# A change to a kernel

A Trainium2 kernel in Tile. Each change is traced through the code before it is run; then its result is given, and at the end why.

## The inputs

From the reference program:

~~~python
D_MODEL = 1024
BATCH = 1
SEQ = 1024
DEPTH = 1
D_MIX = D_MODEL
D_CONV = D_MIX // 2
CONV_GROUPS = 8
D_GLA = D_MIX - D_CONV
GLA_HEADS = 4
HEAD_V = D_GLA // GLA_HEADS
HEAD_K = HEAD_V // 2
D_GLA_K = GLA_HEADS * HEAD_K
GATE_RANK = 16
GATE_NORMALIZER = 16.0
CHUNK = 64
D_FF = 2816
CONV_WIDTH = 3
EPS = 1e-6
SPLIT_SIZES = (D_CONV, D_CONV, D_CONV,
               D_GLA_K, D_GLA_K, D_GLA, D_GLA,
               GATE_RANK, GATE_RANK)
D_IN = sum(SPLIT_SIZES)
N_MIXERS = 2
RMS_EPS = 1e-6
MLA_HEADS = 8
QK_NOPE_DIM = 128
QK_ROPE_DIM = 64
V_HEAD_DIM = 128
Q_LORA_RANK = 384
KV_LORA_RANK = 256
ROPE_THETA = 10000.0
Q_BLOCK = 128
MLA_WIDTH = MLA_HEADS * V_HEAD_DIM
MLA_QK_DIM = QK_NOPE_DIM + QK_ROPE_DIM
MLA_IN_WIDTH = Q_LORA_RANK + KV_LORA_RANK + QK_ROPE_DIM + MLA_WIDTH
HYENA_WIDTH = D_MODEL
HYENA_ORDER = 2
SHORT_CONV = 3
POS_EMB_DIM = 33
POS_BANDS = (POS_EMB_DIM - 1) // 2
FILTER_HIDDEN = 64
N_DIRS = 2
DECAY_TARGET = 1e-2
FAST_DECAY_PCT = 0.3
def setup_inputs(seed=0):
    out = dict(first_inputs(seed))
    for name, value in second_inputs(seed + 1).items():
        if name != "x":
            out[name + "_2"] = value
    return out
def setup_inputs(seed=0):
    import zlib
    import numpy as np
    out = dict(_drawn_inputs(seed))
    spreads = {}
    factors = {'gate_bias_fwd': 4.613,
     'gate_bias_bwd': 4.299,
     'l0_norm_2': 8.0,
     'l0_q_norm_2': 8.0,
     'l0_kv_norm_2': 8.0,
     'final_norm_2': 5.9}
    for name, (base, spread) in spreads.items():
        noise = np.random.default_rng([zlib.crc32(name.encode()), seed]).standard_normal(out[name].shape)
        drawn = base * np.exp(spread * noise) if base else spread * noise
        out[name] = jnp.asarray(drawn.astype(out[name].dtype))
    for name, factor in factors.items():
        out[name] = (out[name] * factor).astype(out[name].dtype)
    return out
~~~

## The kernel

This version passes the check below.

~~~python
import math
from contextlib import ExitStack
import concourse.bass as bass
import concourse.tile as tile
from concourse import mybir
from concourse.masks import make_identity
from concourse._compat import with_exitstack
F32 = mybir.dt.float32
F32R = mybir.dt.float32r
I32 = mybir.dt.int32
AF = mybir.ActivationFunctionType
ALU = mybir.AluOpType
AX = mybir.AxisListType
PSUM = bass.MemoryType.PSUM
DRAM = bass.MemoryType.DRAM
P = 128
L = 1024
D = 1024
NB = L // P
KT = D // P
D_CONV = 512
GLA_HEADS = 4
DK = 64
DV = 128
CHUNK = 64
NCH = L // CHUNK
D_FF = 2816
FF_T = D_FF // P
EPS = 1e-6
HEADS = 8
NOPE = 128
ROPE = 64
VD = 128
Q_RANK = 384
KV_RANK = 256
QT = Q_RANK // P
KVT = KV_RANK // P
SCALE = (NOPE + ROPE) ** -0.5
OFF_GB, OFF_GC, OFF_GV = 0, 512, 1024
OFF_Q, OFF_K, OFF_V, OFF_GO, OFF_LR = 1536, 1792, 2048, 2560, 3072
UNITS = ((0, 1, 2), (3, 4, 5), (6, 7))
class Block:
    def __init__(self, tc, a):
        self.tc, self.nc, self.a = tc, tc.nc, a
    def pool(self, ctx, name, bufs=1, **kw):
        return ctx.enter_context(self.tc.tile_pool(name=name, bufs=bufs, reuse_waits="tile", **kw))
    def psum(self, name="ps"):
        return self.ps.tile([P, 1024], F32, tag="ps", name=name)
    def bank(self, tag, name, bufs=None):
        return self.ps.tile([P, 512], F32, tag=tag, name=name, bufs=bufs)
    def split(self, src, hi, lo, scale=None):
        nc = self.nc
        if scale is None:
            return (nc.scalar.copy(hi, src).ins,
                    nc.vector.tensor_tensor(lo, src, hi.bitcast(F32), ALU.subtract).ins)
        else:
            nc.scalar.activation(hi, src, AF.Copy, scale=scale)
            nc.vector.scalar_tensor_tensor(lo, src, scale, hi.bitcast(F32), ALU.mult, ALU.subtract)
    def mm3(self, out, lh, ll, rh, rl, start, stop):
        mm = self.nc.tensor.matmul
        mm(out, lh, rh, start=start, stop=False)
        mm(out, lh, rl, start=False, stop=False)
        mm(out, ll, rh, start=False, stop=stop)
    def mean(self, ss, n, more=None, w=1):
        nc = self.nc
        ms = self.small.tile([P, 8], F32, tag="ms", name="ms")
        if more is None:
            nc.vector.tensor_scalar(ms[:, :w], ss, 1.0 / n, EPS, ALU.mult, ALU.add)
        else:
            nc.vector.scalar_tensor_tensor(ms[:, :w], ss, 1.0 / n, more[:, :w], ALU.mult, ALU.add)
        return ms
    def power(self, ms, w=1):
        r = self.small.tile([P, 8], F32, tag="rstd", name="rstd")
        self.nc.gpsimd.tensor_tensor(r[:, :w], ms[:, :w], self.mhalf[:, :w], ALU.pow)
        return r
    def rstd(self, ss, n, w=1):
        return self.power(self.mean(ss, n, w=w), w)
    def sumsq(self, src, junk):
        ss = self.small.tile([P, 1], F32, tag="ss", name="ss")
        self.nc.scalar.activation(junk, src, AF.Square, accum_out=ss)
        return ss
    def rows(self, *srcs):
        held = []
        def get():
            held.extend(self.row(s) for s in srcs if len(held) < len(srcs))
            return held
        return get
    def row(self, src, tag="grow", bufs=2):
        g = self.pp.tile([P, src.shape[-1]], F32, tag=tag, name="grow", bufs=bufs)
        self.nc.sync.dma_start(g, src.partition_broadcast(P))
        return g
    def weight(self, src, kt, m, view=None, out=None):
        nc = self.nc
        v = lambda t: t[:, :kt * m].rearrange("p (k m) -> p k m", k=kt)
        raw = v(self.wp.tile([P, 1024], F32, tag="wr", name="wr"))
        if view is None:
            nc.sync.dma_start(raw, src.rearrange("(k p) m -> p k m", p=P))
        else:
            for k in range(kt):
                nc.sync.dma_start(view(raw[:, k]), src[k])
        hi, lo = out or [v(self.wp.tile([P, 1024], F32R, tag=tag, name=tag)) for tag in ("wh", "wl")]
        self.split(raw, hi, lo)
        return hi, lo
    def cm_half(self, ps, w, j, m=P):
        for k in range(KT):
            self.mm3(ps[:m], w[0][:, k], w[1][:, k], self.xh[j][:, k], self.xl[j][:, k], k == 0, k == KT - 1)
    def chan_major(self, src, m=P):
        w = self.weight(src, KT, m)
        ps = self.psum("ps_cm")
        for j in range(2):
            self.cm_half(ps[:, j * 512:(j + 1) * 512], w, j, m)
        return ps
    def norm(self, xb, g, hn):
        r = self.rstd(self.sumsq(xb, hn), D)
        return self.nc.vector.scalar_tensor_tensor(hn, xb, r[:, :1], g, ALU.mult, ALU.mult)
    def to_x(self, hn, b):
        ps = self.psum("ps_t")
        for k in range(KT):
            self.nc.tensor.transpose(ps[:, k * P:(k + 1) * P], hn[:, k * P:(k + 1) * P], self.ident)
        s = slice((b % 4) * P, (b % 4 + 1) * P)
        return self.split(ps.rearrange("p (k t) -> p k t", k=KT), self.xh[b // 4][:, :, s], self.xl[b // 4][:, :, s])
    def drain(self, n=None):
        while self.pending and n != 0:
            self.pending.pop(0)()
            n = None if n is None else n - 1
    def stream(self, ks, fetch, mult, post, name):
        seq = [(u, x) for u in range(len(UNITS)) for x in range(len(ks))]
        ahead = 2
        ops = {f: fetch(UNITS[f[0]], ks[f[1]]) for f in seq[:ahead]}
        at = 0
        for u, unit in enumerate(UNITS):
            x = 0
            while x < len(ks):
                n = ahead if x == 0 else 1
                for f in seq[at + ahead:at + ahead + n]:
                    if f not in ops:
                        ops[f] = fetch(UNITS[f[0]], ks[f[1]])
                if x == 0:
                    self.drain(len(UNITS[u - 1]) if u else 0)
                    ps = [self.psum(name) for _ in unit]
                for i in range(len(unit)):
                    for y in range(x, x + n):
                        mult(ps[i], ops[u, y], i, unit[i], y == 0, y == len(ks) - 1)
                x, at = x + n, at + n
                self.drain(1)
            self.drain()
            steps = [post(b, p_) for b, p_ in zip(unit, ps)]
            self.pending = [f for fs in zip(*steps) for f in fs]
    def outproj(self, act, w, order, post):
        def fetch(unit, k):
            n = len(unit) * P
            raw = self.sp.tile([P, 3 * P], F32, tag="ar", name="ar", bufs=3)[:, :n]
            self.nc.sync.dma_start(raw, act[k * P:(k + 1) * P, unit[0] * P:unit[0] * P + n])
            ah = self.pp.tile([P, 3 * P], F32R, tag="ah", name="ah", bufs=3)
            al = self.pp.tile([P, 3 * P], F32R, tag="al", name="al", bufs=3)
            self.split(raw, ah[:, :n], al[:, :n])
            return (ah, al) + tuple(t[:, 0] for t in w(k))
        def mult(ps, ops, i, b, first, last):
            ah, al, wh, wl = ops
            s = slice(i * P, (i + 1) * P)
            for j in range(2):
                c = slice(j * 512, (j + 1) * 512)
                self.mm3(ps[:, c], ah[:, s], al[:, s], wh[:, c], wl[:, c], first, last)
        self.stream(order, fetch, mult, post, "ps_o")
    def setup(self):
        nc, c, a = self.nc, self.const, self.a
        self.ident = c.tile([P, P], F32, name="ident")
        make_identity(nc, self.ident)
        self.identr = c.tile([P, P], F32R, name="identr")
        nc.vector.tensor_copy(self.identr, self.ident)
        self.mhalf = c.tile([P, 8], F32, name="mhalf")
        nc.vector.memset(self.mhalf, -0.5)
    def columns(self):
        nc, c, a = self.nc, self.const, self.a
        rows = self.pp.tile([P, 2, P], F32, tag="rows", name="rows")
        nc.vector.memset(rows, 0.0)
        nc.sync.dma_start(rows[:88, 0], a["conv_ffn"][0, 0:2].rearrange("w (t p) -> (w t) p", p=P))
        nc.sync.dma_start(rows[88:100, 0], a["conv_a"][0].rearrange("w (t p) -> (w t) p", p=P))
        nc.sync.dma_start(rows[100:104, 0, :DK], a["gate_bias_fwd"].rearrange("o (h p) -> (o h) p", p=DK))
        nc.sync.dma_start(rows[100:104, 0, DK:], a["gate_bias_bwd"].rearrange("o (h p) -> (o h) p", p=DK))
        nc.sync.dma_start(rows[104:105, 0], a["gla_head_norm"])
        nc.sync.dma_start(rows[:44, 1], a["conv_ffn"][0, 2:3].rearrange("w (t p) -> (w t) p", p=P))
        ps = self.psum("ps_cols")
        for i in range(2):
            nc.tensor.transpose(ps[:, i * P:(i + 1) * P], rows[:, i], self.ident)
        cols = c.tile([P, 2 * P], F32, name="cols")
        nc.vector.tensor_copy(cols, ps[:, :2 * P])
        cf = lambda w, t: cols[:, w * 44 + t:w * 44 + t + 1] if w < 2 else cols[:, P + t:P + t + 1]
        self.conv_ffn = cf
        self.conv_a = lambda w, t: cols[:, 88 + w * 4 + t:88 + w * 4 + t + 1]
        self.gate_bias = lambda h: cols[:, 100 + h:101 + h]
        self.head_norm = cols[:, 104:105]
    def mixer_in(self):
        nc, tc, a = self.nc, self.tc, self.a
        with ExitStack() as ctx:
            pp = self.pp = self.pool(ctx, "p0")
            self.ps = self.pool(ctx, "ps0", bufs=2, space=PSUM)
            xs, hs = {}, {}
            def load(b):
                xs[b] = pp.tile([P, D], F32, tag="xb", name="xb", bufs=4)
                nc.sync.dma_start(xs[b], a["x"][0, b * P:(b + 1) * P])
            def norm(b):
                hs[b] = pp.tile([P, D], F32, tag="hn", name="hn", bufs=2)
                return self.norm(xs[b], g, hs[b])
            load(0)
            wv = pp.tile([P, KT, 512], F32, name="wv")
            wvh = pp.tile([P, KT, 512], F32R, name="wvh")
            wvl = pp.tile([P, KT, 512], F32R, name="wvl")
            src = a["w_in"][0].rearrange("(k p) c -> p k c", p=P)[:, :, OFF_V:OFF_V + 512]
            g = self.row(a["norm_mix_pre"][0], bufs=1)
            for k in range(0, KT, 2):
                nc.sync.dma_start(wv[:, k:k + 2], src[:, k:k + 2])
            load(1)
            after = norm(0).ins,
            for n in range(2):
                with ExitStack() as c:
                    for i in after:
                        c.enter_context(tc.issue_after(i))
                    for k in range(n * 4, n * 4 + 4):
                        self.split(wv[:, k], wvh[:, k], wvl[:, k])
                if n == 0:
                    after = self.to_x(hs[0], 0)
            for b in range(NB):
                if b + 2 < NB:
                    load(b + 2)
                if b + 1 < NB:
                    norm(b + 1)
                    self.to_x(hs[b + 1], b + 1)
                ps = self.bank("v", "ps_v")
                s = slice((b % 4) * P, (b % 4 + 1) * P)
                for k in range(KT):
                    self.mm3(ps, self.xh[b // 4][:, k, s], self.xl[b // 4][:, k, s], wvh[:, k], wvl[:, k], k == 0, k == KT - 1)
                nc.scalar.copy(self.vt[:, b], ps)
            self.columns()
    def mixer(self):
        nc, tc, a = self.nc, self.tc, self.a
        w_in = a["w_in"][0]
        vt = self.vt
        with ExitStack() as ctx:
            pp = self.pp = self.pool(ctx, "p1")
            self.ps = self.pool(ctx, "ps1", bufs=3, space=PSUM)
            def gbank(name):
                return self.ps.tile([P, 512], F32, tag="g", name=name, bufs=5)
            def halves(off, m=P):
                w = self.weight(w_in[:, off:off + m], KT, m)
                for j in range(2):
                    ps = self.bank("cm", "ps_cm")
                    self.cm_half(ps, w, j, m)
                    yield j, slice(j * 512, (j + 1) * 512), ps
            lr3 = pp.tile([96, L], F32R, tag="lr3", name="lr3")
            raw = self.wp.tile([P, 1024], F32, tag="wr", name="wr")[:, :KT * 32].rearrange("p (k m) -> p k m", k=KT)
            nc.sync.dma_start(raw, w_in[:, OFF_LR:OFF_LR + 32].rearrange("(k p) m -> p k m", p=P))
            whl = self.wp.tile([P, 1024], F32R, tag="wh", name="wh")[:, :KT * 64].rearrange("p (k m) -> p k m", k=KT)
            self.split(raw, whl[:, :, :32], whl[:, :, 32:])
            for j in range(2):
                c = slice(j * 512, (j + 1) * 512)
                ps = self.bank("cm", "ps_cm")
                for k in range(KT):
                    for x in (self.xh, self.xl):
                        nc.tensor.matmul(ps[:64], whl[:, k], x[j][:, k], start=x is self.xh and k == 0,
                                         stop=x is self.xl and k == KT - 1)
                lr = pp.tile([32, 512], F32, tag="sc", name="lr", bufs=2)
                nc.scalar.copy(lr, ps[32:64])
                nc.vector.tensor_tensor(lr, ps[:32], lr, ALU.add)
                nc.scalar.copy(lr3[0:32, c], lr)
                nc.vector.tensor_tensor(lr3[32:64, c], lr, lr3[0:32, c].bitcast(F32), ALU.subtract)
                nc.scalar.copy(lr3[64:96, c], lr)
            graw = pp.tile([32, 512], F32, tag="sc", name="graw", bufs=2)
            nc.vector.memset(graw, 0.0)
            gv = graw.rearrange("r (h e d) -> r h e d", h=GLA_HEADS, e=2)
            nc.sync.dma_start(gv[0:16, :, 0], a["gate_up_fwd"][0].rearrange("r (h d) -> r h d", h=GLA_HEADS))
            nc.sync.dma_start(gv[16:32, :, 1], a["gate_up_bwd"][0].rearrange("r (h d) -> r h d", h=GLA_HEADS))
            g3 = pp.tile([96, 512], F32R, tag="g3", name="g3")
            nc.scalar.copy(g3[0:32], graw)
            nc.scalar.copy(g3[32:64], graw)
            nc.vector.tensor_tensor(g3[64:96], graw, g3[0:32].bitcast(F32), ALU.subtract)
            ones = pp.tile([P, 2, CHUNK], F32, name="ones")
            nc.gpsimd.memset(ones, 1.0)
            for e, sgn in enumerate((1, -1)):
                for r in (slice(0, 64), slice(64, P)):
                    nc.gpsimd.affine_select(out=ones[r, e], in_=ones[r, e], pattern=[[sgn, CHUNK]], compare_op=ALU.is_ge,
                                            fill=0.0, base=0, channel_multiplier=-sgn)
            mask = pp.tile([P, 2, CHUNK], I32, name="mask")
            nc.vector.tensor_copy(mask, ones)
            smask = pp.tile([P, NCH, CHUNK], F32, name="smask")
            nc.vector.memset(smask, 1.0)
            nc.vector.memset(smask[:64, :, 0:1], 0.0)
            nc.vector.memset(smask[64:, :, CHUNK - 1:CHUNK], 0.0)
            sm = smask.rearrange("p c i -> p (c i)")
            sz = pp.tile([P, 2, 4, CHUNK], F32, name="sz")
            nc.gpsimd.memset(sz, 0.0)
            dd = {}
            def evac(nm, t, off, func, scale=1.0):
                d = dd[nm, t] = self.dram.tile([P, L], F32, name=f"{nm}d{t}")
                for j, c, ps in halves(off + t * P):
                    ev = pp.tile([P, 512], F32, tag="ev", name="ev", bufs=2)
                    nc.scalar.activation(ev, ps, func, scale=scale)
                    nc.sync.dma_start(d[:, c], ev)
            def qk(t):
                evac("q", t, OFF_Q, AF.Copy, DK ** -0.5)
                evac("k", t, OFF_K, AF.Copy)
            def conv(t):
                gc = pp.tile([P, L], F32, tag="cv", name="cv")
                for j, c, ps in halves(OFF_GC + t * P):
                    nc.scalar.copy(gc[:, c], ps)
                for j, c, ps in halves(OFF_GV + t * P):
                    nc.vector.tensor_tensor(gc[:, c], ps, gc[:, c], ALU.mult)
                acc = pp.tile([P, L], F32, tag="ca", name="ca")
                nc.scalar.activation(acc, gc, AF.Copy, scale=self.conv_a(1, t))
                nc.vector.scalar_tensor_tensor(acc[:, 1:], gc[:, :-1], self.conv_a(0, t), acc[:, 1:], ALU.mult, ALU.add)
                nc.vector.scalar_tensor_tensor(acc[:, :-1], gc[:, 1:], self.conv_a(2, t), acc[:, :-1], ALU.mult, ALU.add)
                for j, c, ps in halves(OFF_GB + t * P):
                    ev = pp.tile([P, 512], F32, tag="ev", name="ev", bufs=2)
                    nc.vector.tensor_tensor(ev, ps, acc[:, c], ALU.mult)
                    nc.sync.dma_start(self.y1[t * P:(t + 1) * P, c], ev)
            c3 = lambda t: t.rearrange("p (c i) -> p c i", c=NCH)
            half = [slice(0, 512), slice(512, 1024)]
            def front(h):
                t1 = pp.tile([P, L], F32, tag="t1", name="t1")
                la = pp.tile([P, L], F32, tag="la", name="la")
                for c in half:
                    ps = gbank("ps_g")
                    nc.tensor.matmul(ps, g3[:, h * P:(h + 1) * P], lr3[:, c], start=True, stop=True)
                    nc.scalar.activation(t1[:, c], ps, AF.Abs, bias=self.gate_bias(h))
                    nc.vector.tensor_scalar(la[:, c], ps, self.gate_bias(h), 0.0, ALU.add, ALU.min)
                nc.scalar.activation(t1, t1, AF.Exp, scale=-1.0)
                nc.scalar.activation(t1, t1, AF.Ln, bias=1.0)
                nc.vector.tensor_tensor(la, la, t1, ALU.subtract)
                cum = pp.tile([P, L], F32, tag="t1", name="cum")
                nc.vector.tensor_tensor_scan(cum[:64], sm[:64], la[:64], 0.0, ALU.mult, ALU.add)
                nc.vector.tensor_tensor_scan(cum[64:, ::-1], sm[64:, ::-1], la[64:, ::-1], 0.0, ALU.mult, ALU.add)
                e1 = pp.tile([P, L], F32, tag="e1", name="e1", bufs=2)
                e2 = pp.tile([P, L], F32, tag="e2", name="e2")
                e3 = pp.tile([P, L], F32, tag="la", name="e3")
                dec = self.small.tile([P, NCH], F32, tag="dec", name="dec", bufs=2)
                cc = c3(cum)
                lf, lb = cc[:64, :, CHUNK - 1:CHUNK], cc[64:, :, 0:1]
                iv = 1.0 / 16.0
                nc.vector.tensor_tensor(c3(e3)[:64], lf.to_broadcast([64, NCH, CHUNK]), cc[:64], ALU.subtract)
                nc.vector.tensor_tensor(c3(e3)[64:], lb.to_broadcast([64, NCH, CHUNK]), cc[64:], ALU.subtract)
                nc.scalar.activation(e3, e3, AF.Exp, scale=iv)
                nc.scalar.activation(e2, cum, AF.Exp, scale=-iv)
                nc.scalar.activation(e1, cum, AF.Exp, scale=iv)
                nc.scalar.activation(dec[:64].rearrange("p (c o) -> p c o", o=1), lf, AF.Exp, scale=iv)
                nc.scalar.activation(dec[64:].rearrange("p (c o) -> p c o", o=1), lb, AF.Exp, scale=iv)
                qk2 = []
                r = slice((h % 2) * 64, (h % 2 + 1) * 64)
                for nm in ("q", "k"):
                    t = pp.tile([P, L], F32, tag=nm + "2", name=nm + "2")
                    nc.sync.dma_start(t[:64], dd[nm, h // 2][r])
                    nc.sync.dma_start(t[64:], dd[nm, h // 2][r])
                    qk2.append(t)
                q2, k2 = qk2
                nc.vector.tensor_tensor(e3, e3, k2, ALU.mult)
                nc.vector.tensor_tensor(e2, e2, k2, ALU.mult)
                nc.vector.tensor_tensor(e1, e1, q2, ALU.mult)
                return e1, e2, e3, dec
            def states(h, qin, kin, kout, dec):
                hv = slice(h * DV, (h + 1) * DV)
                kt = pp.tile([P, NB, P], F32, tag="kt", name="kt")
                kv = pp.tile([P, NCH, DV], F32, tag="kv", name="kv")
                kv4 = kv.rearrange("p (b e) d -> p b e d", e=2)
                for g in (0, 1):
                    ps = gbank("ps_kt")
                    for b in range(4):
                        nc.tensor.transpose(ps[:, b * P:(b + 1) * P], kout[:, (g * 4 + b) * P:(g * 4 + b + 1) * P], self.ident)
                    nc.scalar.copy(kt[:, g * 4:g * 4 + 4].rearrange("p b d -> p (b d)"), ps)
                sc = []
                for g in (0, 1):
                    pkv = [gbank("ps_kv") for _ in range(2)]
                    for b in range(4):
                        for e in (0, 1):
                            r = slice(e * 64, (e + 1) * 64)
                            nc.tensor.matmul(pkv[e][:, b * DV:(b + 1) * DV], kt[r, g * 4 + b], vt[r, g * 4 + b, hv], start=True, stop=True)
                    for e in (0, 1):
                        nc.scalar.copy(kv4[:, g * 4:g * 4 + 4, e], pkv[e].rearrange("p (b d) -> p b d", b=4))
                    for e in (0, 1):
                        ps = gbank("ps_s")[:, :4 * CHUNK].rearrange("p (b i) -> p b i", b=4)
                        r = slice(e * 64, (e + 1) * 64)
                        for c in range(8):
                            s = slice((g * 8 + c) * CHUNK, (g * 8 + c + 1) * CHUNK)
                            nc.tensor.matmul(ps[(c % 2) * 64:(c % 2 + 1) * 64, c // 2], kin[r, s], qin[r, s], start=True, stop=True)
                        nc.vector.copy_predicated(sz[:, e], mask[:, e:e + 1].to_broadcast([P, 4, CHUNK]), ps)
                    t = pp.tile([P, 4, CHUNK], F32, tag="sc", name="sc", bufs=2)
                    nc.vector.tensor_tensor(t, sz[:, 0], sz[:, 1], ALU.add)
                    sc.append(t)
                st = pp.tile([P, NCH, DV], F32, tag="st", name="st")
                nc.gpsimd.memset(st[:64, 0], 0.0)
                nc.gpsimd.memset(st[64:, NCH - 1], 0.0)
                for i in range(NCH - 1):
                    for lo, c, n in ((0, i, i + 1), (64, NCH - 1 - i, NCH - 2 - i)):
                        r = slice(lo, lo + 64)
                        nc.vector.scalar_tensor_tensor(st[r, n], st[r, c], dec[r, c:c + 1], kv[r, c], ALU.mult, ALU.add)
                return sc, st
            def outputs(h, qin, sc, st):
                hv = slice(h * DV, (h + 1) * DV)
                on = pp.tile([P, NB, DV], F32, tag="kt", name="on")
                for g in (0, 1):
                    po = gbank("ps_og")
                    for i in range(8):
                        r = slice((i % 2) * 64, (i % 2 + 1) * 64)
                        nc.tensor.matmul(po[r, (i // 2) * DV:(i // 2 + 1) * DV], sc[g][r, i // 2], vt[r, g * 4 + i // 2, hv],
                                         start=i < 2, stop=False, skip_group_check=True)
                    for i in range(8):
                        r, c = slice((i % 2) * 64, (i % 2 + 1) * 64), g * 8 + i
                        nc.tensor.matmul(po[r, (i // 2) * DV:(i // 2 + 1) * DV], qin[:, c * CHUNK:(c + 1) * CHUNK], st[:, c],
                                         start=False, stop=True, skip_group_check=True)
                    o = on[:, g * 4:g * 4 + 4]
                    nc.scalar.activation(o.rearrange("p b d -> p (b d)"), po, AF.Square)
                    ss = self.small.tile([P, 4], F32, tag="ss8", name="ss8", bufs=2)
                    nc.vector.reduce_sum(ss, o, axis=AX.X)
                    r4 = self.rstd(ss, DV, 4)
                    nc.vector.tensor_tensor(o, po.rearrange("p (b d) -> p b d", b=4),
                                            r4[:, :4].rearrange("p (b o) -> p b o", o=1).to_broadcast([P, 4, DV]), ALU.mult)
                for g in (0, 1):
                    ps = gbank("ps_ot")
                    for b in range(4):
                        nc.tensor.transpose(ps[:, b * P:(b + 1) * P], on[:, g * 4 + b], self.ident)
                    c = half[g]
                    sg = pp.tile([P, 512], F32, tag="sg", name="sg", bufs=1)
                    nc.sync.dma_start(sg, dd["go", h][:, c])
                    nc.vector.scalar_tensor_tensor(sg, ps, self.head_norm, sg, ALU.mult, ALU.mult)
                    nc.sync.dma_start(self.y1[D_CONV + h * P:D_CONV + (h + 1) * P, c], sg)
            go = lambda t: evac("go", t, OFF_GO, AF.Silu)
            qk(0)
            f = front(0)
            qk(1)
            go(0)
            go(1)
            go(2)
            go(3)
            for h in range(GLA_HEADS):
                with tc.high_priority():
                    sc, st = states(h, *f)
                    qin = f[0]
                    if h + 1 < GLA_HEADS:
                        f = front(h + 1)
                    outputs(h, qin, sc, st)
                conv(h)
    def residual(self, b, ps, x_in, x_out, rows):
        nc = self.nc
        g_post, g_pre = rows()
        t = self.tp.tile([P, D], F32, tag="t", name="t", bufs=3)
        xr = self.pp.tile([P, D], F32, tag="xr", name="xr", bufs=3)
        def scale():
            nc.sync.dma_start(xr, x_in[b * P:(b + 1) * P])
            r = self.rstd(self.sumsq(ps, t), D)
            nc.vector.scalar_tensor_tensor(t, ps, r[:, :1], g_post, ALU.mult, ALU.mult)
        def add():
            nc.vector.tensor_tensor(xr, t, xr, ALU.add)
            nc.sync.dma_start(x_out[b * P:(b + 1) * P], xr)
            self.norm(xr, g_pre, t)
        return scale, add, lambda: self.to_x(t, b)
    def conv_mlp(self):
        nc, a = self.nc, self.a
        w_up = a["w_up"][0]
        for i in range(FF_T):
            tiles = (i, FF_T + i)
            ws, pss = [], []
            for t in tiles:
                ws.append(self.weight(w_up[:, t * P:(t + 1) * P], KT, P))
                if i:
                    pss.append(self.psum("ps_cm"))
                    for j in range(2):
                        self.cm_half(pss[-1][:, j * 512:(j + 1) * 512], ws[-1], j)
            if not i:
                self.drain(2)
                pss = [self.psum("ps_cm") for _ in tiles]
                for j in range(2):
                    for w, ps in zip(ws, pss):
                        self.cm_half(ps[:, j * 512:(j + 1) * 512], w, j)
                    self.drain()
            acc = []
            for t, ps in zip(tiles, pss):
                y = self.pp.tile([P, L], F32, tag="yc", name="yc", bufs=6)
                nc.scalar.activation(y, ps, AF.Copy, scale=self.conv_ffn(1, t))
                nc.vector.scalar_tensor_tensor(y[:, 1:], ps[:, :-1], self.conv_ffn(0, t), y[:, 1:], ALU.mult, ALU.add)
                nc.vector.scalar_tensor_tensor(y[:, :-1], ps[:, 1:], self.conv_ffn(2, t), y[:, :-1], ALU.mult, ALU.add)
                acc.append(y)
            nc.scalar.activation(acc[0], acc[0], AF.Silu)
            nc.vector.tensor_tensor(acc[1], acc[0], acc[1], ALU.mult)
            nc.sync.dma_start(self.gd[i * P:(i + 1) * P], acc[1])
    def rope(self, x1, x2, o1, o2, cos, sin, tmp):
        tt = self.nc.vector.tensor_tensor
        tt(o1, x1, cos, ALU.mult)
        tt(tmp, x2, sin, ALU.mult)
        tt(o1, o1, tmp, ALU.subtract)
        tt(o2, x1, sin, ALU.mult)
        tt(tmp, x2, cos, ALU.mult)
        tt(o2, o2, tmp, ALU.add)
    def mla_in(self):
        nc, a, pp = self.nc, self.a, self.pp
        w = a["l0_w_in_2"]
        gq = self.row(a["l0_q_norm_2"], tag="gq", bufs=1)
        gkv = self.row(a["l0_kv_norm_2"], tag="gkv", bufs=1)
        cos = pp.tile([P, NB, 32], F32, name="cos")
        sin = pp.tile([P, NB, 32], F32, name="sin")
        nc.sync.dma_start(cos, a["cos"].rearrange("(b p) f -> p b f", p=P))
        nc.sync.dma_start(sin, a["sin"].rearrange("(b p) f -> p b f", p=P))
        ch, cl = self.ch, self.cl
        W = Q_RANK + KV_RANK + ROPE
        NC = QT + KVT
        def post(b, p_):
            kv = p_[:, 512:512 + KV_RANK]
            pe = p_[:, 512 + KV_RANK:512 + KV_RANK + ROPE]
            cn = pp.tile([P, NC * P + P], F32, tag="cn", name="cn", bufs=3)
            def norms():
                r1 = self.rstd(self.sumsq(p_[:, :Q_RANK], cn[:, :Q_RANK]), Q_RANK)
                r2 = self.rstd(self.sumsq(kv, cn[:, Q_RANK:NC * P]), KV_RANK)
                ro = cn[:, NC * P:]
                tmp = pp.tile([P, 32], F32, tag="rt", name="rt", bufs=2)
                self.rope(pe[:, :32], pe[:, 32:], ro[:, :32], ro[:, 32:64], cos[:, b], sin[:, b], tmp)
                nc.vector.tensor_copy(ro[:, 64:], ro[:, :64])
                nc.vector.scalar_tensor_tensor(cn[:, :Q_RANK], p_[:, :Q_RANK], r1[:, :1], gq, ALU.mult, ALU.mult)
                nc.vector.scalar_tensor_tensor(cn[:, Q_RANK:NC * P], kv, r2[:, :1], gkv, ALU.mult, ALU.mult)
            def turn():
                pt = self.psum("ps_ct")
                for k in range(NC + 1):
                    nc.tensor.transpose(pt[:, k * P:(k + 1) * P], cn[:, k * P:(k + 1) * P], self.ident)
                bs = slice(b * P, (b + 1) * P)
                self.split(pt[:, :NC * P].rearrange("p (k t) -> p k t", k=NC), ch[:, :, bs], cl[:, :, bs])
                self.split(pt[:, NC * P:(NC + 1) * P], self.ka[:, bs], self.kb[:, bs])
            return norms, turn
        def mult(ps, ops, i, b, first, last):
            s = slice((b % 4) * P, (b % 4 + 1) * P)
            k, wh, wl = ops
            lh, ll = self.xh[b // 4][:, k, s], self.xl[b // 4][:, k, s]
            self.mm3(ps[:, :Q_RANK], lh, ll, wh[:, 0, :Q_RANK], wl[:, 0, :Q_RANK], first, last)
            self.mm3(ps[:, 512:512 + W - Q_RANK], lh, ll, wh[:, 0, Q_RANK:], wl[:, 0, Q_RANK:], first, last)
        self.stream(list(range(KT)), lambda unit, k: (k,) + self.weight(w[k * P:(k + 1) * P, :W], 1, W), mult, post, "ps_c")
        def gate(t):
            ps = self.chan_major(w[:, W + t * P:W + (t + 1) * P])
            ev = pp.tile([P, L], F32, tag="evg", name="evg", bufs=2)
            nc.scalar.activation(ev, ps, AF.Silu)
            nc.sync.dma_start(self.sgd[t], ev)
        uq = a["l0_w_uq_2"].rearrange("(k p) (h e) -> k p h e", p=P, h=HEADS)
        def q_pe(g, u):
            if u == 0:
                self.wpe = self.weight([uq[k, :, g * 4:g * 4 + 4, NOPE:] for k in range(QT)], QT, 256,
                                       lambda t: t.rearrange("p (h e) -> p h e", h=4))
            wh, wl = self.wpe
            ps = self.psum("ps_tk")
            for i in range(4):
                s = slice((u * 4 + i) * P, (u * 4 + i + 1) * P)
                for k in range(QT):
                    self.mm3(ps[:, i * 256:(i + 1) * 256], ch[:, k, s], cl[:, k, s], wh[:, k], wl[:, k], k == 0, k == QT - 1)
            x = ps.rearrange("p (b h e) -> p b h e", b=4, h=4)
            rp = pp.tile([P, 4, 4, ROPE], F32, tag="rp", name="rp")
            tmp = pp.tile([P, 4, 4, 32], F32, tag="rpt", name="rpt")
            bc = lambda t: t[:, u * 4:u * 4 + 4].rearrange("p b (o f) -> p b o f", o=1).to_broadcast([P, 4, 4, 32])
            self.rope(x[..., :32], x[..., 32:], rp[..., :32], rp[..., 32:], bc(cos), bc(sin), tmp)
            hl = pp.tile([P, 16, 2, ROPE], F32R, tag="hl", name="hl")
            self.split(rp.rearrange("p b h e -> p (b h) e"), hl[:, :, 0], hl[:, :, 1], SCALE)
            def turn(h2):
                pt = self.ps.tile([P, 1024], F32R, tag="ps", name="ps_pt")
                for h in range(2):
                    for i in range(4):
                        nc.tensor.transpose(pt[:, (h * 4 + i) * P:(h * 4 + i + 1) * P],
                                            hl[:, i * 4 + h2 * 2 + h].rearrange("p e d -> p (e d)"), self.identr)
                ev = pp.tile([P, 1024], F32, tag="evg", name="evp", bufs=2)
                nc.scalar.copy(ev, pt.bitcast(F32))
                for h in range(2):
                    nc.sync.dma_start(self.qpd[g * 4 + h2 * 2 + h][:, u * 512:(u + 1) * 512], ev[:, h * 512:(h + 1) * 512])
            return [lambda: turn(0), lambda: turn(1)]
        gate(0)
        self.drain(2)
        gate(1)
        self.drain()
        for i in range(4):
            self.pending = q_pe(i // 2, i % 2)
            gate(2 + i)
            self.drain()
        gate(6)
        gate(7)
    def attention(self):
        nc, pp, a = self.nc, self.pp, self.a
        heads, scores, units, vs = {}, {}, {}, {}
        wuq, wukv = a["l0_w_uq_2"], a["l0_w_ukv_2"]
        ukv = wukv.rearrange("(k p) (h e) -> k p h e", p=P, h=HEADS)
        ch, cl = self.ch, self.cl
        def prepare(h, alloc):
            q = [pp.tile([P, 2, 512], F32R, tag="q", name="q", bufs=3) for _ in range(2)]
            k = pp.tile([P, 2, L], F32R, tag="k", name="k", bufs=2)
            qp = pp.tile([P, L], F32R, tag="qp", name="qp", bufs=2)
            nc.gpsimd.dma_start(qp, self.qpd[h])
            if h % 2 == 0:
                for x in range(2):
                    vs[h + x] = pp.tile([P, 2, NB, VD], F32R, tag="v", name="v", bufs=3)
            heads[h] = q, k, qp, vs[h], [None, None]
            w = {}
            def proj(nm, src, k0, kn, j, scale, out):
                if j == 0:
                    w[nm] = self.weight(src, kn, P)
                ps = alloc()
                for x in range(kn):
                    c = slice(j * 512, (j + 1) * 512)
                    self.mm3(ps, w[nm][0][:, x], w[nm][1][:, x], ch[:, k0 + x, c], cl[:, k0 + x, c], x == 0, x == kn - 1)
                self.split(ps, out[:, 0], out[:, 1], scale)
            def values(u):
                if u == 0:
                    w["v"] = self.weight([ukv[x, :, h:h + 2, NOPE:] for x in range(KVT)], KVT, 256,
                                         lambda t: t.rearrange("p (h e) -> p h e", h=2))
                ps = alloc()
                for i in range(2):
                    s = slice((u * 2 + i) * P, (u * 2 + i + 1) * P)
                    for x in range(KVT):
                        self.mm3(ps[:, i * 256:(i + 1) * 256], ch[:, QT + x, s], cl[:, QT + x, s], w["v"][0][:, x], w["v"][1][:, x],
                                 x == 0, x == KVT - 1)
                p4 = ps.rearrange("p (b h e) -> p h b e", b=2, h=2)
                for x in range(2):
                    self.split(p4[:, x], vs[h + x][:, 0, u * 2:u * 2 + 2], vs[h + x][:, 1, u * 2:u * 2 + 2])
            wq = wuq[:, h * (NOPE + ROPE):h * (NOPE + ROPE) + NOPE]
            wk = wukv[:, h * (NOPE + VD):h * (NOPE + VD) + NOPE]
            kc = lambda j: k[:, :, j * 512:(j + 1) * 512]
            steps = [lambda: proj("k", wk, QT, KVT, 0, None, kc(0)), lambda: proj("k", wk, QT, KVT, 1, None, kc(1)),
                     lambda: proj("q", wq, 0, QT, 0, SCALE, q[0]), lambda: proj("q", wq, 0, QT, 1, SCALE, q[1])]
            if h % 2 == 0:
                steps += [lambda u=u: values(u) for u in range(4)]
            return steps
        def score(g):
            h, b = divmod(g, NB)
            q, k, qp = heads[h][:3]
            q, s, sl = q[b // 4], slice(b * P, (b + 1) * P), slice((b % 4) * P, (b % 4 + 1) * P)
            ps = self.psum("ps_s")
            for j in range(2):
                c = slice(j * 512, (j + 1) * 512)
                nc.tensor.matmul(ps[:, c], q[:, 0, sl], k[:, 0, c], start=True, stop=False)
                nc.tensor.matmul(ps[:, c], q[:, 0, sl], k[:, 1, c], start=False, stop=False)
                nc.tensor.matmul(ps[:, c], q[:, 1, sl], k[:, 0, c], start=False, stop=False)
                nc.tensor.matmul(ps[:, c], qp[:, s], self.ka[:, c], start=False, stop=False)
                nc.tensor.matmul(ps[:, c], qp[:, s], self.kb[:, c], start=False, stop=True)
            nm = self.small.tile([P, 1], F32, tag="nm", name="nm")
            nc.vector.reduce_max(nm, ps, axis=AX.X, negate=True)
            e = pp.tile([P, L], F32, tag="e", name="e", bufs=3)
            sm = self.small.tile([P, 1], F32, tag="sm", name="sm")
            nc.scalar.activation(e, ps, AF.Exp, bias=nm, accum_out=sm)
            rs = self.small.tile([P, 1], F32, tag="rs", name="rs")
            nc.vector.reciprocal(rs, sm)
            nc.gpsimd.tensor_scalar(e, e, rs, 1.0, ALU.mult, ALU.mult)
            scores[g] = e
        def probs(g):
            e = scores.pop(g)
            u, i = divmod(g, 2)
            if i == 0:
                units[u] = (pp.tile([P, NB, 256], F32R, tag="pth", name="pth", bufs=3),
                            pp.tile([P, NB, 256], F32R, tag="ptl", name="ptl", bufs=2))
            pt = self.psum("ps_pt")
            for kt in range(NB):
                nc.tensor.transpose(pt[:, kt * P:(kt + 1) * P], e[:, kt * P:(kt + 1) * P], self.ident)
            s = slice(i * P, (i + 1) * P)
            self.split(pt.rearrange("p (k t) -> p k t", k=NB), units[u][0][:, :, s], units[u][1][:, :, s])
        def values(u):
            h, w = divmod(u, 4)
            v, sg = heads[h][3:]
            j = w // 2
            c = slice(j * 512, (j + 1) * 512)
            if w % 2 == 0:
                heads[h, "po"] = self.ps.tile([P, 512], F32, tag="po", name="po", bufs=1)
                sg[j] = pp.tile([P, 512], F32, tag="sg", name="sg", bufs=2)
                nc.sync.dma_start(sg[j], self.sgd[h][:, c])
            po = heads[h, "po"]
            pth, ptl = units.pop(u)
            o = po[:, (w % 2) * 256:(w % 2 + 1) * 256]
            for x, r in ((0, pth), (1, pth), (0, ptl)):
                for kt in range(NB):
                    nc.tensor.matmul(o, v[:, x, kt], r[:, kt], start=r is pth and x + kt == 0, stop=r is ptl and kt == NB - 1)
            if w % 2:
                nc.vector.tensor_tensor(sg[j], po, sg[j], ALU.mult)
                nc.sync.dma_start(self.y2[j][h * P:(h + 1) * P], sg[j])
        def spread(h):
            st = prepare(h, pj)
            k0, k1, q0, q1 = st[:4]
            v = st[4:] or [None] * 4
            return [k0, k1, q0, v[0], q1, v[1], v[2], v[3]]
        pj = lambda: self.ps.tile([P, 512], F32, tag="pj", name="ps_pj", bufs=1)
        wide = lambda: self.psum("ps_pj")[:, :512]
        slots = [pj, wide, wide, wide] * 2
        for f in prepare(0, lambda: slots.pop(0)()):
            f()
        n = HEADS * NB
        score(0)
        score(1)
        for g in range(n):
            h, b = divmod(g, NB)
            if b == 0:
                if h + 1 < HEADS:
                    steps = spread(h + 1)
                else:
                    wh, wl = self.c_tiles()
                    steps = [lambda k=k: self.w_out(k, wh[:, k:k + 1], wl[:, k:k + 1]) for k in range(QT + KVT)]
                    steps = [lambda: self.act(0, 0), lambda: self.act(1, 0)] + steps + [None]
            if g + 2 < n:
                score(g + 2)
            probs(g)
            if g == n - 2:
                self.first = pj()
                self.out_mm(self.first, 0, 0, range(3))
            if g == n - 1:
                self.out_mm(self.first, 0, 0, range(3, QT + KVT))
            if g % 2 == 0 and g >= 2:
                values(g // 2 - 1)
            if steps[b]:
                steps[b]()
            if g == n - 2:
                self.act(0, 1)
                self.act(1, 1)
        values(n // 2 - 1)
    def w_out(self, k, hi, lo):
        self.weight(self.a["l0_w_out_2"][k * P:(k + 1) * P], 1, D, out=(hi, lo))
        self.wo[k] = hi[:, 0], lo[:, 0]
    def act(self, b, part=None):
        src = self.y2[b // 4][:, b % 4 * P:(b % 4 + 1) * P].rearrange("(k p) t -> p k t", p=P)
        if not part:
            self.acts[b] = [self.wp.tile([P, KT, P], dt, tag=tag, name=tag) for tag, dt in (("wr", F32), ("wh", F32R), ("wl", F32R))]
        k = slice(None) if part is None else (slice(0, KT - 1), slice(KT - 1, KT))[part]
        raw, hi, lo = [t[:, k] for t in self.acts[b]]
        self.nc.sync.dma_start(raw, src[:, k])
        self.split(raw, hi, lo)
    def out_mm(self, ps, b, j, ks):
        c = slice(j * 512, (j + 1) * 512)
        for k in ks:
            hi, lo = [t[:, k] for t in self.acts[b][1:]]
            self.mm3(ps, hi, lo, self.wo[k][0][:, c], self.wo[k][1][:, c], k == 0, k == KT - 1)
    def final(self, ctx, psb):
        nc, a, pp = self.nc, self.a, self.pp
        for k in range(QT + KVT, KT):
            self.w_out(k, *[pp.tile([P, 1, D], F32R, name=f"w{x}{k}") for x in "hl"])
        g = self.row(a["final_norm_2"], bufs=1)
        for b in range(NB):
            if b + 2 < NB:
                self.act(b + 2)
            xr = pp.tile([P, D], F32, tag="xr", name="xr", bufs=3)
            nc.sync.dma_start(xr, self.x2[b * P:(b + 1) * P])
            t = pp.tile([P, D], F32, tag="t", name="t", bufs=2)
            ms = None
            for j in range(2):
                c = slice(j * 512, (j + 1) * 512)
                ps = self.bank("ob", "ps_o", 8) if b else (self.first if j == 0 else self.psum("ps_o")[:, :512])
                self.out_mm(ps, b, j, range(KT) if b + j else range(QT + KVT, KT))
                nc.vector.tensor_tensor(xr[:, c], ps, xr[:, c], ALU.add)
                ss = self.sumsq(xr[:, c], t[:, c])
                ms = self.mean(ss, D, ms)
                nc.vector.tensor_tensor(xr[:, c], xr[:, c], g[:, c], ALU.mult)
            r = self.power(ms)
            for j in range(2):
                c = slice(j * 512, (j + 1) * 512)
                if j == 0:
                    nc.scalar.activation(t[:, c], xr[:, c], AF.Copy, scale=r[:, :1])
                else:
                    nc.vector.tensor_scalar(t[:, c], xr[:, c], r[:, :1], None, ALU.mult)
                nc.sync.dma_start(a["out"][0, b * P:(b + 1) * P, c], t[:, c])
            if not b:
                psb.close()
                self.ps = self.pool(ctx, "psC", space=PSUM)
    def run(self):
        a = self.a
        self.pending, self.acts, self.wo = [], {}, {}
        with ExitStack() as top:
            self.const = self.pool(top, "const")
            self.small = self.pool(top, "small", bufs=4)
            self.wp = self.pool(top, "wp", bufs=3)
            self.dram = top.enter_context(self.tc.tile_pool(name="dram", bufs=1, space=DRAM))
            dt = lambda shape, name: self.dram.tile(shape, F32, name=name)
            self.y1 = dt([D, L], "y1")
            self.y2 = [dt([D, 512], f"y2{j}") for j in range(2)]
            self.x1, self.x2 = dt([L, D], "x1"), dt([L, D], "x2")
            self.gd = dt([D_FF, L], "gd")
            self.sgd = [dt([P, L], f"sgd{h}") for h in range(HEADS)]
            self.qpd = [dt([P, L], f"qpd{h}") for h in range(HEADS)]
            self.setup()
            xs = ExitStack()
            xp = self.pool(xs, "xp", side="right")
            self.xh = [xp.tile([P, KT, 512], F32R, name=f"xh{j}") for j in range(2)]
            self.xl = [xp.tile([P, KT, 512], F32R, name=f"xl{j}") for j in range(2)]
            self.sp = self.pool(xs, "sp", side="right")
            with ExitStack() as s1:
                self.vt = self.pool(s1, "vt").tile([P, NB, 512], F32, name="vt")
                self.mixer_in()
                self.mixer()
            psa = ExitStack()
            self.ps = self.pool(psa, "psA", bufs=4, space=PSUM)
            self.tp = self.pool(xs, "tp", side="right")
            with ExitStack() as s1:
                self.pp = self.pool(s1, "p3")
                g12 = self.rows(a["norm_mix_post"][0], a["norm_ffn_pre"][0])
                self.outproj(self.y1, lambda k: self.weight(a["w_out"][0, k * P:(k + 1) * P], 1, D), [4, 5, 6, 7, 0, 1, 2, 3],
                             lambda b, ps: self.residual(b, ps, a["x"][0], self.x1, g12))
                self.drain(2)
                self.conv_mlp()
                g34 = self.rows(a["norm_ffn_post"][0], a["l0_norm_2"])
                self.outproj(self.gd, lambda k: self.weight(a["w_down"][0, k * P:(k + 1) * P], 1, D), list(range(FF_T)),
                             lambda b, ps: self.residual(b, ps, self.x1, self.x2, g34))
                self.drain(2)
                self.drain(2)
            with ExitStack() as s0:
                cp = self.pool(s0, "cp")
                self.c_tiles = lambda: [cp.tile([P, QT + KVT, L], F32R, tag=x, name=x) for x in ("ch", "cl")]
                self.ch, self.cl = self.c_tiles()
                self.ka = cp.tile([P, L], F32R, name="ka")
                self.kb = cp.tile([P, L], F32R, name="kb")
                with ExitStack() as s1:
                    self.pp = self.pool(s1, "p7")
                    self.mla_in()
                psa.close()
                xs.close()
                psb = ExitStack()
                self.ps = self.pool(psb, "psB", bufs=3, space=PSUM)
                with ExitStack() as s1:
                    self.pp = self.pool(s1, "p8")
                    self.attention()
                with ExitStack() as s1:
                    self.pp = self.pool(s1, "p9")
                    self.final(s1, psb)
def block_kernel(tc, *args):
    Block(tc, dict(zip(_INS + ["cos", "sin", "out"], args))).run()
_INS = ["x", "norm_mix_pre", "norm_mix_post", "norm_ffn_pre", "norm_ffn_post", "w_in", "conv_a", "gate_up_fwd",
        "gate_bias_fwd", "gate_up_bwd", "gate_bias_bwd", "gla_head_norm", "w_out", "w_up", "conv_ffn", "w_down",
        "l0_norm_2", "l0_w_in_2", "l0_q_norm_2", "l0_w_uq_2", "l0_kv_norm_2", "l0_w_ukv_2", "l0_w_out_2", "final_norm_2"]
_OUTS = [((1, 1024, 1024), "float32")]
def kernel(**inputs):
    import numpy as _np
    import concourse.bacc as _bacc
    import concourse.tile as _tile
    from concourse import mybir as _mybir
    from concourse.bass_utils import run_bass_kernel_spmd as _run
    nc = _bacc.Bacc("TRN2", target_bir_lowering=False, num_devices=1)
    arrays, args = {}, []
    def given(name, a):
        arrays[name] = a
        args.append(nc.dram_tensor(name, a.shape, _mybir.dt.from_np(a.dtype), kind="ExternalInput").ap())
    for name in _INS:
        given(f"in_{name}_dram", _np.ascontiguousarray(inputs[name]))
    inv = 1.0 / (_np.float32(10000.0) ** (_np.arange(0, ROPE, 2, dtype=_np.float32) / _np.float32(ROPE)))
    ang = (_np.arange(L, dtype=_np.float32)[:, None] * inv[None, :].astype(_np.float32)).astype(_np.float32)
    given("cos_dram", _np.cos(ang).astype(_np.float32))
    given("sin_dram", _np.sin(ang).astype(_np.float32))
    for i, (shape, dtype) in enumerate(_OUTS):
        dt = _mybir.dt.from_np(_np.dtype(dtype))
        args.append(nc.dram_tensor(f"out_{i}_dram", shape, dt, kind="ExternalOutput").ap())
    with _tile.TileContext(nc) as tc:
        block_kernel(tc, *args)
    r = _run(nc, [arrays], core_ids=[0])
    got = tuple(r.results[0][f"out_{i}_dram"] for i in range(len(_OUTS)))
    return got[0]
~~~

## The check

Each version is built for the chip and then run in the instruction-level simulator with its race detector on. The run must end, and the outputs must be finite and agree with the reference within bounds. A version can fail by a data race, a semaphore race, a deadlock, NaN or inf, wrong values, a read of memory that it has not written, or a refusal by the build. The simulator fills memory that was never written with NaN and refuses most reads of bytes that still belong to an earlier tile. Tile gives a tile its slot at its first write; tiles of one tag take their slots in the order in which the code first writes them, while other ready work may be reordered; a deadlock over slots is found when the kernel is built. The race detector takes semaphore waits and drains, with what follows from them, as order. Queue order serves between TensorE's matmuls and transposes, except in the row-tile case below; on another engine it does not order a compute instruction's write after an earlier compute instruction's read, whatever the distance. It also counts as data races, when nothing orders them, two engines on one PSUM bank and 32-partition quadrant, reads included; two matmuls from different row tiles of one tiling mode into one bank and quadrant; and two Pool instructions in which different Q7 cores both read or both write the same 16 partitions, the cores being counted from each operand's start partition. A wait on an engine's compute instruction covers its earlier compute instructions. Most reads of SBUF or PSUM bytes last written under another tensor's name are refused, padding included.

## Change 1, to the kernel above

~~~diff
--- before.py
+++ after.py
@@ -151,8 +151,8 @@
             n = len(unit) * P
             raw = self.sp.tile([P, 3 * P], F32, tag="ar", name="ar", bufs=3)[:, :n]
             self.nc.sync.dma_start(raw, act[k * P:(k + 1) * P, unit[0] * P:unit[0] * P + n])
-            ah = self.pp.tile([P, 3 * P], F32R, tag="ah", name="ah", bufs=3)
-            al = self.pp.tile([P, 3 * P], F32R, tag="al", name="al", bufs=3)
+            ah = self.sp.tile([P, 3 * P], F32R, tag="ah", name="ah", bufs=2)
+            al = self.sp.tile([P, 3 * P], F32R, tag="al", name="al", bufs=2)
             self.split(raw, ah[:, :n], al[:, :n])
             return (ah, al) + tuple(t[:, 0] for t in w(k))
         def mult(ps, ops, i, b, first, last):
@@ -259,13 +259,13 @@
                     for x in (self.xh, self.xl):
                         nc.tensor.matmul(ps[:64], whl[:, k], x[j][:, k], start=x is self.xh and k == 0,
                                          stop=x is self.xl and k == KT - 1)
-                lr = pp.tile([32, 512], F32, tag="sc", name="lr", bufs=2)
+                lr = pp.tile([32, 512], F32, tag="ev", name="lr", bufs=2)
                 nc.scalar.copy(lr, ps[32:64])
                 nc.vector.tensor_tensor(lr, ps[:32], lr, ALU.add)
                 nc.scalar.copy(lr3[0:32, c], lr)
                 nc.vector.tensor_tensor(lr3[32:64, c], lr, lr3[0:32, c].bitcast(F32), ALU.subtract)
                 nc.scalar.copy(lr3[64:96, c], lr)
-            graw = pp.tile([32, 512], F32, tag="sc", name="graw", bufs=2)
+            graw = pp.tile([32, 512], F32, tag="ev", name="graw", bufs=2)
             nc.vector.memset(graw, 0.0)
             gv = graw.rearrange("r (h e d) -> r h e d", h=GLA_HEADS, e=2)
             nc.sync.dma_start(gv[0:16, :, 0], a["gate_up_fwd"][0].rearrange("r (h d) -> r h d", h=GLA_HEADS))
~~~

### Trace

1. Hunk by hunk.
 - Hunk 1, `outproj.fetch`: `ah` and `al` ([P, 384] F32R, 1536 B per partition each) move from `self.pp` (pool p3) to `self.sp`, and `bufs` goes from 3 to 2.
 - Hunk 2, `mixer`: `lr` ([32, 512] F32) goes from tag `sc` to `ev`, two buffers as before.
 - Hunk 3, `mixer`: `graw` likewise. Tag `sc` then holds only `t`, [P, 4, 64] F32.

2. Slots for `ah`/`al`. `stream` fetches f0 and f1, then at x = 0 has n = 2 and fetches f2 and f3 before any `mult`. Can two slots lock? f0 and f1 take both; f2's split waits for f0's release. The first mults, `for y in range(x, x + n)`, use only ops 0 and 1, for i = 0, 1, 2, so they never need f2. Their last readers free f0 and f1, and f2 and f3 follow in order. With n = 1 after that, f4 is fetched before mult 2 and waits on f2, whose mult needs only f2. No cycle.

3. Unit boundary, u = 1, at = 8. Ops 8 and 9 hold the slots; f10 and f11 wait on their mults. Those need `ps` slots: 4 in all, 3 held by unit 0. `self.drain(3)` issues the three `scale` steps that release them. These are later in code than the f10 split on ScalarE and VectorE, but use other tags and are ready, so they may go ahead. They read `ps`, `t` and `xr`, never `ah`. This closes. The weight tags keep three slots; f11's `wh` waits for op 8, which the same mults free.

4. Tag `ev` in the mixer. First writes run lr0, lr1, graw, then the `evac` tiles. graw needs lr0's slot, freed by `nc.scalar.copy(lr3[64:96, c], lr)`. The first `evac` tile needs lr1's, and the next graw's, freed by the `g3` writes. None of those wait on a later `ev`. Rows 0:32 are written before they are read: `nc.scalar.copy(lr, ps[32:64])` and `nc.vector.memset(graw, 0.0)`. Nothing reads rows 32:128 under these names.

5. Space is the remaining question, since `sp` is opened with `xp` and lives until `xs.close()`. It was 3 × 1536 = 4608 B and becomes 4608 + 4 × 1536 = 10752 B, in every phase from `mixer_in` through `mla_in`. By the Trainium skill's SBUF page, 224 KiB less 16 KiB of descriptor scratch leaves about 208 KiB, 212992 B.
 - Common: const 512 + 512 + 32 + 1024 = 2080; small about 960; wp 9 × 4096 = 36864. Sum 39904.
 - xp: 4 × 16384 = 65536.

6. Mixer phases: 39904 + 65536 + 10752 + vt 16384 = 132576.
 - p0: xb 16384, hn 8192, wv/wvh/wvl 49152, grow 4096, rows 1024 = 78848. Total 211424, which leaves 1568 B.
 - p1: lr3 4096, sc 2048, g3 2048, ones and mask 1024, smask 4096, sz 2048, ev 4096, cv 4096, ca 4096, t1 4096, la 4096, e1 8192, e2 4096, q2 4096, k2 4096, kt 4096, kv 8192, st 8192, sg 2048 = 78848. Total again 211424. With the old `sc` size it would be 213472, over the limit; hunks 2 and 3 remove that.

7. The p3 phase: 39904 + 65536 + 10752 + tp 12288 = 128480, plus grow 8192, xr 12288 and yc 24576 = 173536. Ample.

8. The `mla_in` phase. `with ExitStack() as s1: ... self.mla_in()` ends before `xs.close()`, so xp, sp and tp are all still open. p3 is closed, so moving `ah`/`al` out of it gives nothing back here.
 - Held: 39904 + 65536 + 10752 + 12288 = 128480.
 - cp: ch and cl 2 × 20480, ka and kb 2 × 4096 = 49152. Sum 177632.
 - p7: gq 1536, gkv 1024, cos and sin 2048, cn 3 × 3072 = 9216, rt 256, evg 8192, rp 4096, rpt 2048, hl 8192 = 36608.
 - Total 214240, which is 1248 B over 212992. With the old `sp` it is 208096, which fits.

9. Could small's rounding carry the excess? The whole pool is 960 B, less than 1248, so even dropping it leaves an overflow. The later `c_tiles` call reuses tags ch and cl and adds nothing; `nc.gpsimd.dma_start(qp, ...)` in attention uses the software descriptor path, so the carveout is in use.

10. Weighing: slot order, tag reuse and first writes all close. Space closes in the mixer phases by 1568 B but not in `mla_in`, where `sp` and tp stand beside cp and p7. The forecast is that the build finds no room for pool p7, before anything is simulated. The remaining doubt is the exact limit, which the page gives only approximately.

Verdict before the run: the build refuses it (chance of passing: 10 in 100).

### Result

The version was refused by the build.

~~~text
ValueError: Not enough space for pool "p7" with 35.75 kb per partition, max_allocated=0 in MemoryType.SB. There was 34.375 kb per partition left
  Pool allocated at kernel.py:46
  line 841, in kernel: block_kernel(tc, *args)
  line 815, in block_kernel: Block(tc, dict(zip(_INS + ["cos", "sin", "out"], args))).run()
  line 758, in run: with ExitStack() as top:
~~~

## Trying a fix

Step 8 found this: its 36608 B for p7 is the message's 35.75 kb, while only 34.375 kb, 35200 B, was left. At least 1408 B must go; a third `ar` buffer in the same long-lived `sp` is 1536 B, while `ah`/`al` stay moved.

~~~diff
--- before.py
+++ after.py
@@ -150,5 +150,5 @@
         def fetch(unit, k):
             n = len(unit) * P
-            raw = self.sp.tile([P, 3 * P], F32, tag="ar", name="ar", bufs=3)[:, :n]
+            raw = self.sp.tile([P, 3 * P], F32, tag="ar", name="ar", bufs=2)[:, :n]
             self.nc.sync.dma_start(raw, act[k * P:(k + 1) * P, unit[0] * P:unit[0] * P + n])
             ah = self.sp.tile([P, 3 * P], F32R, tag="ah", name="ah", bufs=2)
~~~

Dropping one `ar` buffer leaves 35200 + 1536 = 36736 B for p7's 36608 B, a margin of 128 B. An `ar` slot is freed by the split two fetches earlier. At a unit boundary, the loads of f10 and f11 wait on the splits of f8 and f9, which need only mults of the previous unit, so no cycle forms. The remaining risk is a fault in the `ah`/`al` or `ev` reuse that the space error hid; steps 2 to 4 argue against one. Chance of passing: 88 in 100.

The patched version passed the check.

The run confirms that 1536 B is enough room for p7 and that the build, slot order included, closes with two buffers each for `ar`, `ah` and `al`; the patched version was not run on a chip. The patch cures the fault for the check and gives up one activation load ahead. Cutting `cn` to two buffers would free 3072 B, but no run tested that. Hunks 2 and 3 were not tested alone.

## Why change 1 failed

The rule is that every SBUF pool open at one moment must fit in a partition together. It comes from the message, which weighs p7 against what the open pools left. Before the change, `ah` and `al` lay in p3, whose `with ExitStack() as s1` ends before p7 opens. The change gave space back in p3, where it was not short, and added 6144 B where p7 needs it; without them 41344 B would have been left.

On a chip. The build refuses this version, so no program exists and nothing reaches a chip.

The trace in hindsight. The forecast was right, with the right cause and pool, and step 8 decided it.

One figure is false. Step 8 says "1248 B over 212992"; the message gives 1408 B. So 160 B more were held, or the limit is lower, than steps 5 and 8 assumed; the message does not show which. Step 9 argues from that same 1248, yet its conclusion stands, since 1408 exceeds 960 as well. The margin of 1568 B in steps 6 and 10 rests on the same limit and may be off by the same 160 B. Step 3 is also loose in saying that the `scale` steps read `ps`, `t` and `xr`: of these they read only `ps`, and write `t` and `xr`; its point that they never touch `ah` stands.

The limit came from a page's approximate figure, a doubt step 10 names; the result settles it for p7. The refused build did not test the finding of steps 2 to 4 that the slots close. The patched version passed with those lines in place, so its run bears that finding out.

To carry over. When a tile moves from a short-lived pool to one that stays open longer, add up every phase in which the longer-lived pool is open, not only the phase that uses the tile. Here the phase that failed never touches `ah` or `al`.
